# A change to a kernel

A Trainium2 kernel in raw Bass. Each change is traced through the code before it is run; then its result is given, and at the end why.

## The inputs

From the reference program:

~~~python
D_MODEL = 1024
BATCH = 1
SEQ = 512
DEPTH = 2
CHUNK = 64
Q_BLOCK = 128
EPS = 1e-6
N_A = (DEPTH + 1) // 2
N_B = DEPTH - N_A
D_FF = 2816
S5_GROUP = 16
S5_GROUPS = D_MODEL // S5_GROUP
S5_STATE = 64
S5_DT_MIN = 1e-3
S5_DT_MAX = 1e-1
MLA_HEADS = 8
NOPE_DIM = 128
ROPE_DIM = 64
V_DIM = 128
Q_LORA = 256
KV_LORA = 128
ROPE_BASE = 10000.0
kernel_name = "yoco_s5_mla_macaron_trunk"
~~~

The reference program's inputs, by name, type and shape:

~~~text
x: float32 [1, 512, 1024]
positions: int32 [1, 512]
norm_gains: float32 [2, 3, 1024]
ffn_w_in: float32 [2, 2, 1024, 5632]
ffn_w_out: float32 [2, 2, 2816, 1024]
s5_lambda_re: float32 [1, 64, 64]
s5_lambda_im: float32 [1, 64, 64]
s5_log_step: float32 [1, 64]
s5_b_re: float32 [1, 64, 64, 16]
s5_b_im: float32 [1, 64, 64, 16]
s5_c_re: float32 [1, 64, 16, 64]
s5_c_im: float32 [1, 64, 16, 64]
s5_d: float32 [1, 1024]
s5_w_glu: float32 [1, 1024, 2048]
kv_in_norm: float32 [1024]
w_dkv: float32 [1024, 192]
kv_latent_norm: float32 [128]
w_ukv: float32 [128, 2048]
mla_w_dq: float32 [1, 1024, 256]
mla_q_norm: float32 [1, 256]
mla_w_uq: float32 [1, 256, 1536]
mla_w_o: float32 [1, 1024, 1024]
final_norm: float32 [1024]
~~~

## The kernel

This version passes the check below. Parts that the changes do not touch are left out, as marked.

~~~python
import numpy as np
import concourse.bass as bass
from concourse import mybir
F32 = mybir.dt.float32
F32R = mybir.dt.float32r
I32 = mybir.dt.int32
ALU = mybir.AluOpType
ACT = mybir.ActivationFunctionType
AX = mybir.AxisListType
P = 128
SEQ = 512
D = 1024
DT = D // P
FF = 2816
FT = FF // P
HEADS = 8
QK_SCALE = float(1.0 / np.sqrt(192.0))
EPS = 1e-6
NEG = -3.0e38
GROUPS, GC, ST = 64, 16, 64
T = 8
STEPS = SEQ // T
GB = 8
BLOCKS = GROUPS // GB
# ... lines 25 to 28 left out
M = T + 1
RING = 4
AHEAD = 3
FFN_PACKS = 3 * FT
HALF = FT // 2
FFN0A1 = 0
FFN0A2 = FFN0A1 + 3 * HALF
# ... lines 36 to 44 left out
N_PACKS = FFN1B + FFN_PACKS
N_LOADS = N_PACKS
TILES = {FFN0A1: HALF, FFN0A2: HALF, FFN0B: FT, FFN1A: FT, FFN1B: FT}
# ... lines 48 to 57 stand in the diff
C_LAT, C_QN, C_SGN, C_SGNR, C_INVF = 64, 65, 67, 68, 69
N_COLS = 70
O_B, O_COS, O_SIN, O_C, O_T = 0, 1024, 1536, 2048, 3072
OPS = 4096
def build(nc, xT, wstream, cols, consts, mask, pos, lam, bcd, dskip, out):
    ops_dram = nc.dram_tensor("s5_ops", [BLOCKS, P, OPS], F32, kind="Internal").ap()
    u_dram = nc.dram_tensor("s5_u", [D, T, STEPS], F32, kind="Internal").ap()
    y_dram = nc.dram_tensor("s5_y", [D, T, STEPS], F32, kind="Internal").ap()
    base = (nc.sbuf_base + 31) // 32 * 32
    def at(name, shape, dt, offset):
        return nc.alloc_sbuf_tensor_at(name, shape, dt, offset=base + offset)
    K = 1024
    o_x, o_h, o_g, o_w, o_raw, o_s = 0, 16 * K, 48 * K, 136 * K, 168 * K, 184 * K
    X = at("x_res", [P, DT, SEQ], F32, o_x)
    H = at("h_split", [P, DT, 2, SEQ], F32R, o_h)
    G = at("g_split", [P, FT, 2, SEQ], F32R, o_g)
    W = at("w_split", [P, RING, 2, 1024], F32R, o_w)
    RAW = at("w_raw", [P, RING, 1024], F32, o_raw)
    RSTD = at("rstd", [P, SEQ], F32, o_s)
    GT = at("gate", [P, SEQ], F32, o_s + 2 * K)
    UT = at("up", [P, SEQ], F32, o_s + 4 * K)
    ACC = at("sq_sum", [P, SEQ], F32, o_s + 6 * K)
    SQ = at("sq", [P, 2, SEQ], F32, o_s + 8 * K)
    CN = at("c_kv", [P, SEQ], F32, o_s + 12 * K)
    KR = at("k_rope", [P, SEQ], F32, o_s + 14 * K)
    COS = at("rope_cos", [P, SEQ], F32, o_s + 16 * K)
    SIN = at("rope_sin", [P, SEQ], F32, o_s + 18 * K)
    o_c = o_s + 20 * K
# ... lines 86 to 91 stand in the diff
    t_at = [o_g + HALF * 4 * K]
    def tmp(name, shape, dt=F32):
        t = at(name, shape, dt, t_at[0])
# ... lines 95 to 97 left out
    LAM = tmp("lam", [P, 3, GROUPS])
    PW = tmp("lam_pow", [P, 2, M, GROUPS])
    PWS = tmp("lam_pow_signed", [P, 2, M, GROUPS])
    PA = tmp("u64_pow", [P, 2, 8, GROUPS])
    PB = tmp("u8_pow", [P, 2, 8, GROUPS])
    EC = tmp("e_coef", [P, 2, GROUPS])
# ... lines 104 to 106 left out
    OUTB = tmp("ops_out", [P, 2048])
    DS = tmp("d_skip", [GC, GROUPS])
    DI = tmp("d_eye", [GC, GB, GC])
    TM = tmp("s5_tmp", [P, GB * M * GC])
    KT = at("k_window", [GC, GB, 15, GC], F32, o_s + 6 * K)
    WB = at("b_bar", [P, GB * GC], F32, o_s + 14 * K)
    XB = at("b_bar_swapped", [P, GB * GC], F32, o_s + 14 * K + 512)
    S6 = at("s5_small", [P, 24, GROUPS], F32, o_g + HALF * 4 * K - 24 * GROUPS * 4)
# ... lines 115 to 138 left out
    BK = [nc.alloc_psum_tensor(f"bank{i}", [P, SEQ], F32) for i in range(8)]
    def sem(name):
        return nc.alloc_semaphore(name)
    s_raw = [sem(f"pack_loaded{i}") for i in range(RING)]
    s_const, s_early = sem("const_loaded"), sem("lambda_and_columns_loaded")
    s_xin = [sem(f"x_loaded{i}") for i in range(DT)]
    s_bc, s_cpst, s_pos = sem("bc_loaded"), sem("c_op_stored"), sem("positions_loaded")
    s_opdma, s_jp = sem("ops_stored"), sem("swap_loaded")
# ... lines 147 to 153 left out
    s_hi, s_lo, s_used = sem("pack_hi"), sem("pack_lo"), sem("pack_used")
    s_h_hi, s_h_lo = sem("h_hi"), sem("h_lo")
    s_sq, s_sum, s_ssq = sem("sq_ready"), sem("sq_added"), sem("sum_of_squares")
    s_rcp, s_rstd = sem("rms_reciprocal"), sem("rstd_ready")
    s_gate, s_silu, s_read = sem("gate_scaled"), sem("silu_done"), sem("gate_and_up_read")
    s_g_hi, s_g_lo = sem("g_hi"), sem("g_lo")
    s_acc, s_x = sem("x_acc"), sem("x_updated")
    s_sig, s_glu = sem("glu_sigmoid"), sem("glu_gated")
    s_ch = sem("dve_step")
    s_expo, s_args, s_trig = sem("step_exponentials"), sem("angles_reduced"), sem("sin_cos")
# ... lines 164 to 169 stand in the diff
        "h_norm_ready", "step_input", "step_input_copied", "swapped_input", "z_ready", "swapped_z",
        "state_ready", "y_psum", "y_ready"))
    s_ic, s_zc = sem("input_cos_ready"), sem("state_cos_ready")
    s_warm = sem("zeros_for_warming_up")
    s_sq8, s_gained, s_fin = sem("wide_squares_ready"), sem("x_times_gain"), sem("final_half_tiles")
    s_half, s_half_x, s_half_sq, s_half_ssq, s_half_rcp, s_half_rstd = (sem(n) for n in (
        "last_tile_half", "last_tile_half_added", "last_tile_half_squared", "half_sum_of_squares",
        "half_reciprocal", "half_rstd_ready"))
    s_zero, s_kv_read = sem("state_zeroed"), sem("kv_input_read")
    s_y_hi, s_y_lo = sem("y_hi"), sem("y_lo")
    s_cn, s_cnsq = sem("latent_scaled"), sem("latent_squared")
    s_mm, s_ev_a, s_ev_v = sem("mid_product"), sem("mid_read_act"), sem("mid_read_dve")
    s_qr, s_kro, s_rows = sem("q_turned"), sem("k_rope_copied"), sem("mask_rows_loaded")
    s_cs_hi, s_cs_lo, s_cq_hi, s_cq_lo, s_cqsq, s_cqsum = (sem(n) for n in (
        "latent_hi", "latent_lo", "cq_hi", "cq_lo", "cq_squared", "cq_squares_added"))
    s_scores, s_max, s_exp, s_p, s_tp, s_pt, s_o, s_o_hi, s_o_lo = (sem(n) for n in (
        "scores", "neg_max", "exp_done", "probs_ready", "probs_turned", "probs_t_copied",
        "o_ready", "o_hi", "o_lo"))
    FFNS = [FFN0A1, FFN0A2, FFN0B, FFN1A, FFN1B]
# ... lines 189 to 195 stand in the diff
        return BK[(BASE[stage] + 4 + d % 4) % 8]
    def half_bank(q):
        return out_bank(FFN1B, DT - 1) if q == 0 else in_banks(BASE[FFN1B], 1)[1]
    def out_end(stage, d):
        return divmod(TILES[stage] * (d + 1), 8)
# ... lines 201 to 213 left out
    def tiles_done(stage, j):
        return [d for d in range(DT) if 8 * (j - 1) < TILES[stage] * (d + 1) <= 8 * j]
# ... lines 216 to 222 left out
        ins.then_inc(s_used if m in ENDS else s_mm, 1)
# ... lines 224 to 228 left out
    def wait_read(eng, m):
        if m < MSTAT:
            eng.wait_ge(s_cq_lo, m + 1)
            eng.wait_ge(s_cqsq, m + 1)
        elif MK <= m < MCQ:
            eng.wait_ge(s_ev_a, m - MK + 1)
        else:
            eng.wait_ge(s_ev_v, [MSTAT, *range(MCQ, MID)].index(m) + 1)
    def wait_kv_read(eng, k):
        if k < DT - 1:
            eng.wait_ge(s_kv_read, k + 1)
        else:
# ... lines 241 to 259 stand in the diff
        tt(dr, ar, br, ALU.mult)
        link(tt(di, ai, br, ALU.mult))
        tt(dr, dr, t1, ALU.subtract)
        link(tt(di, di, t2, ALU.add))
    def powers(tt, link, tab, top, t1, t2):
        m = 1
        while m < top:
            q = min(m, top - m)
            bc = [tab[:, ri, m:m + 1, :].broadcast_to([P, q, GROUPS]) for ri in range(2)]
            v1, v2 = (t[:, 0:q * GROUPS].rearrange("p (q g) -> p q g", q=q) for t in (t1, t2))
# ... lines 270 to 275 stand in the diff
        c1 = 6.28125
        c2 = float(np.float32(np.round((2 * np.pi - c1) * 2**21) / 2**21))
        for c in (c1, c2, float(np.float32(2 * np.pi - c1 - c2))):
            link(ts(to_cos, n, -c, None, ALU.mult))
            link(tt(ang, ang, to_cos, ALU.add))
        link(ts(ang, ang, 3.1415925, -3.1415925, ALU.min, ALU.max))
        link(ts(to_cos, ang, 0.0, -2.0, ALU.max, ALU.mult))
        link(tt(to_cos, to_cos, ang, ALU.add))
        return ts(to_cos, to_cos, float(np.pi / 2), None, ALU.add)
    def probs(h, t, first, end):
        return PR[h % 2][:, PR_AT[t] + first:PR_AT[t] + end]
# ... lines 287 to 298 stand in the diff
                dst = ops_dram[k]
                sp.dma_start(dst[:, O_B:O_C], OUTB[:]).then_inc(s_opdma, 16)
# ... lines 301 to 322 stand in the diff
                    r = T - 1 - t
                    sp.dma_start(UY[r * GC:(r + 1) * GC, q * QG:(q + 1) * QG, :],
                                 u_dram[q * QD:(q + 1) * QD, t, :].rearrange("(g c) j -> c g j", c=GC)
                                 ).then_inc(s_uld[q], 16)
            for k in range(N_SLOTS, BLOCKS):
                sp.wait_ge(s_yp, k - N_SLOTS + 1)
                sp.dma_start(op_slot(k), ops_dram[k]).then_inc(s_again[k - N_SLOTS], 16)
            for q in range(QUARTERS):
                sp.wait_ge(s_y, BLOCKS // QUARTERS * (q + 1))
# ... lines 332 to 348 left out
        def _(pool):
            chain = [0]
            def link(ins):
                chain[0] += 1
                ins.then_inc(s_pch, 1)
                pool.wait_ge(s_pch, chain[0])
            tt, ts = nc.gpsimd.tensor_tensor, nc.gpsimd.tensor_scalar
            def sum_squares(n, tiles=DT):
                for k in range(1, tiles):
                    pool.wait_ge(s_sq, SUMS[n] * DT + k + 1)
                    if SUMS[n] * (DT - 1) + k > 1:
# ... lines 360 to 366 stand in the diff
                    return (tab[:, ri, 0:n, block_groups(k)].rearrange("p m g -> p g m").unsqueeze(3)
                            .broadcast_to([P, GB, n, GC]))
                def spread(ap, n):
# ... lines 370 to 385 left out
                tt(tmb, spread(XB[:], T), power(PW, 1, T), ALU.mult).then_inc(s_cp, 1)
                pool.wait_ge(s_cp, k * 3 + 3)
                tt(BP[:], BP[:], tmb, ALU.subtract).then_inc(s_made, 1)
                pool.wait_ge(s_made, k + 1)
                pool.dma_start(ops_dram[k][:, O_C:O_T].rearrange("p (g n) -> p g n", g=GB),
                               CP[:, :, 1:M, :].rearrange("p g m c -> p g (m c)")).then_inc(s_cpst, 16)
            nc.gpsimd.memset(RSTD[:], 0.0).then_inc(s_warm, 1)
            pool.dma_start(ONES[:], consts[0]).then_inc(s_const, 16)
# ... lines 394 to 408 stand in the diff
            pool.dma_start(JP[:], consts[2]).then_inc(s_jp, 16)
            for k in range(N_SLOTS):
                if k == 2:
                    pool.wait_ge(s_used, FFN0A2 + 3 * HALF)
# ... lines 413 to 458 left out
        def _(act):
            def split(stage, j, i=None):
                c = stage + j + AHEAD
                if i is None and c >= N_PACKS:
                    return
                r = c % RING
                turn = c // RING + 1
                if i is None:
                    act.wait_ge(s_raw[r], 16 * turn)
                    if c >= RING:
                        act.wait_ge(s_used, c - RING + 1)
                else:
                    act.wait_ge(s_raw[r], i * 16 + 16 * turn)
                    act.wait_ge(s_used, i * 4 + (c - RING + 1))
                nc.scalar.activation(W[:, r, 0, :], RAW[:, r, :], ACT.Copy).then_inc(s_hi, 1)
            def gate(stage, f):
                F = f + F_BASE[stage]
                act.wait_ge(s_gate, F + 1)
                nc.scalar.activation(GT[:], GT[:], ACT.Silu).then_inc(s_silu, 1)
                act.wait_ge(s_read, F + 1)
                nc.scalar.activation(gt_part(f, 0), GT[:], ACT.Copy).then_inc(s_g_hi, 1)
            def h_hi(k, gains, dst):
                nc.scalar.activation(dst[:, k, 0, :], X[:, k, :], ACT.Identity, scale=col(gains + k)).then_inc(s_h_hi, 1)
            def square(n, k):
                if k >= 3:
                    act.wait_ge(s_sum, SUMS[n] * (DT - 1) + k - 2)
                dst = ACC[:] if k == 0 else SQ[:, k % 2, :]
                nc.scalar.activation(dst, X[:, k, :], ACT.Square).then_inc(s_sq, 1)
            def wide_square(stage, k):
                act.wait_ge(s_x, X_BASE[stage] + k + 1)
                nc.scalar.activation(SQ8[:, k, :], X[:, k, :], ACT.Square).then_inc(s_sq8, 1)
# ... lines 490 to 520 stand in the diff
                if n is not None:
                    root(n)
                gate(stage, 0)
                split(stage, 3)
                ffn_in_loop(stage)
            def ffn_out(stage, follow=None, between=None):
                n = TILES[stage]
                split(stage, 2 * n)
                gate(stage, n - 1)
# ... lines 530 to 554 stand in the diff
            ffn_in(FFN0A1, N_IN0A, 1)
            ffn_out(FFN0A1)
            ffn_in(FFN0A2)
            ffn_out(FFN0A2, lambda d: wide_square(FFN0A2, d))
            act.wait_ge(s_opdma, 16 * OPS_STORES * BLOCKS)
# ... lines 560 to 660 left out
            def soft(h, t):
# ... lines 662 to 666 left out
                nc.scalar.activation(probs(h, t, 0, n), BK[t][:, 0:n], ACT.Exp, bias=STAT[:, 4 + t:5 + t],
                                     scale=QK_SCALE, accum_out=STAT[:, 8 + t:9 + t]).then_inc(s_exp, 1)
# ... lines 669 to 719 left out
        def _(dve):
            chain = [0]
            def link(ins):
                chain[0] += 1
                ins.then_inc(s_ch, 1)
                dve.wait_ge(s_ch, chain[0])
            tt, ts, stt = nc.vector.tensor_tensor, nc.vector.tensor_scalar, nc.vector.scalar_tensor_tensor
            def split(stage, j, i=None):
                c = stage + j + AHEAD
                if i is None and c >= N_PACKS:
                    return
                r = c % RING
                dve.wait_ge(s_hi, c + 1 if i is None else i * 4 + (c + 1))
                tt(W[:, r, 1, :], RAW[:, r, :], W[:, r, 0, :].bitcast(F32), ALU.subtract).then_inc(s_lo, 1)
            def gated(stage, f, par, packs_done):
                F = f + F_BASE[stage]
                gb, ub = in_banks(BASE[stage], par)
                dve.wait_ge(s_used, packs_done)
                if not (isinstance(F, int) and F == 0):
                    dve.wait_ge(s_g_lo, F)
                tt(GT[:], gb[:], RSTD[:], ALU.mult).then_inc(s_gate, 1)
                dve.wait_ge(s_silu, F + 1)
                tt(GT[:], GT[:], ub[:], ALU.mult).then_inc(s_read, 1)
                dve.wait_ge(s_g_hi, F + 1)
                tt(gt_part(f, 1), GT[:], gt_part(f, 0).bitcast(F32), ALU.subtract).then_inc(s_g_lo, 1)
            def h_lo(k, gains, dst, base):
                dve.wait_ge(s_h_hi, base + k + 1)
                stt(dst[:, k, 1, :], X[:, k, :], col(gains + k), dst[:, k, 0, :].bitcast(F32),
                    ALU.mult, ALU.subtract).then_inc(s_h_lo, 1)
            def mean_rcp(n, bank, width=D, dst=RSTD):
# ... lines 750 to 774 stand in the diff
                ar, ai = (PA[:, ri, :, gs].rearrange("p a g -> p g a").unsqueeze(3).broadcast_to([P, GB, 8, 8])
                          for ri in range(2))
                br, bi = (PB[:, ri, :, gs].rearrange("p b g -> p g b").unsqueeze(2).broadcast_to([P, GB, 8, 8])
# ... lines 778 to 785 stand in the diff
                tt(st, ai, br, ALU.mult).then_inc(s_phase, 1)
                dve.wait_ge(s_phase, k * 2 + 1)
# ... lines 788 to 802 stand in the diff
                def chan(ap):
                    return ap.rearrange("p (g c) -> p g c", g=GB)
                wb, xb = chan(BC[:, 0, :]), chan(BC[:, 1, :])
# ... lines 806 to 812 stand in the diff
                dve.wait_ge(s_g_lo, F + 1)
                tt(a1, xb, ei, ALU.mult)
                tt(a2, wb, ei, ALU.mult)
                tt(chan(WB[:]), wb, er, ALU.mult)
                tt(chan(XB[:]), xb, er, ALU.mult).then_inc(s_eb, 1)
                dve.wait_ge(s_eb, k + 1)
# ... lines 819 to 862 stand in the diff
                link(stt(UT[:], out_bank(stage, d)[:], 0.5, RSTD[:], ALU.mult, ALU.mult))
                tt(X[:, d, :], X[:, d, :], UT[:], ALU.add).then_inc(s_x, 1)
                dve.wait_ge(s_x, X_BASE[stage] + d + 1)
            def ffn_out(stage, follow=None, last=True):
                n = TILES[stage]
# ... lines 868 to 879 stand in the diff
                    follow(DT - 2)
                add_ffn(stage, DT - 1)
                if follow:
                    follow(DT - 1)
            dve.wait_ge(s_early, 16 * 2)
            dve.wait_ge(s_expo, 1)
# ... lines 886 to 918 stand in the diff
            mean_rcp(N_S5, BK[BASE[FFN0A2]])
            dve.wait_ge(s_rstd, N_S5 + 1)
            for k in range(DT):
                stt(HN[:, k].rearrange("p t j -> p j t"), X[:, k, :].rearrange("p (j t) -> p j t", t=T),
                    col(G_S5 + k), RSTD[:].rearrange("p (j t) -> p j t", t=T), ALU.mult, ALU.mult).then_inc(s_hn, 1)
            nc.vector.memset(XS[:, :, :, 0:1], 0.0).then_inc(s_zero, 1)
            def scan(k):
# ... lines 926 to 929 left out
                for g in range(GB):
                    ins = nc.vector.tensor_tensor_scan(
# ... lines 932 to 1057 left out
            def scale(h, t):
# ... lines 1059 to 1100 left out
            def final(q, k):
                side = HALVES[q]
                if k == DT - 1:
                    dve.wait_ge(s_half_sq, q + 1)
                    ins = stt(X[:, k, side], X[:, k, side], col(G_FIN + k), RSTD[:, side], ALU.mult, ALU.mult)
                else:
                    dve.wait_ge(s_gained, k + 1)
                    ins = tt(X[:, k, side], X[:, k, side], RSTD[:, side], ALU.mult)
# ... lines 1109 to 1120 left out
        def _(pe):
            mm = nc.tensor.matmul
# ... lines 1123 to 1137 left out
            def stat(n, bank):
                pe.wait_ge(s_sum, (SUMS[n] + 1) * (DT - 1))
                mm(bank[:], ONES[:], ACC[:], start=True, stop=True).then_inc(s_ssq, 1)
# ... lines 1141 to 1158 left out
            def in_tile(stage, f, par, base, src, i=None, between=None):
                for q in range(2):
                    if q and between:
                        between()
# ... lines 1163 to 1176 stand in the diff
                       skip_group_check=True)
                for g in range(GB):
# ... lines 1179 to 1190 stand in the diff
                if between:
                    between()
# ... lines 1193 to 1209 stand in the diff
                    for f in range(n):
                        at, part = divmod(d * n + f, 8)
                        if d == 0:
                            pe.wait_ge(s_g_lo, F + f + 1)
                        if part == 0 or f == 0:
                            pack(first + at)
                        ins = three(out_bank(stage, d)[:], *tile(first + at, part), G[:, f, 0, :], G[:, f, 1, :], f == 0)
                        if part == 7:
                            ins.then_inc(s_used, 1)
                    if part != 7:
# ... lines 1220 to 1232 stand in the diff
                    if d >= 2:
                        wide_stat(n, stage, d - 2)
                return between
# ... lines 1236 to 1372 left out
            def turn(h, t):
                i = 4 * h + t
                pe.wait_ge(s_p, i + 1)
                if i >= 2:
                    pe.wait_ge(s_pt, i - 1)
                for a in range(t + 1):
                    last = nc.tensor.transpose(BK[4 + t % 2][:, a * P:(a + 1) * P], probs(h, t, a * P, (a + 1) * P), EYE[:])
                last.then_inc(s_tp, 1)
# ... lines 1381 to 1447 left out
    def gated(at, w, f0, f1):
        packs = column_packs(w)
        up, n = len(packs) // 2, f1 - f0
        s[at:at + 2 * n:2], s[at + 1:at + 2 * n:2] = packs[f0:f1], packs[up + f0:up + f1]
    for at, layer, i, f0, f1 in ((FFN0A1, 0, 0, 0, HALF), (FFN0A2, 0, 0, HALF, FT), (FFN0B, 0, 1, 0, FT),
                                 (FFN1A, 1, 0, 0, FT), (FFN1B, 1, 1, 0, FT)):
# ... lines 1454 to 1496 left out
    lam = np.stack([states(a["s5_lambda_re"][0]), states(a["s5_lambda_im"][0]),
                    np.broadcast_to(a["s5_log_step"][0], (P, GROUPS))], 1)
# ... lines 1499 to 1518 left out
~~~

## The check

Each version is built for the chip and then run in the instruction-level simulator with its race detector on. The run must end, and the outputs must be finite and agree with the reference within bounds. A version can fail by a data race, a semaphore race, a deadlock, NaN or inf, wrong values, a read of memory that it has not written, or a refusal by the build. The simulator fills memory that was never written with NaN and refuses most reads of bytes that still belong to an earlier tile.

## Change 1, to the kernel above

~~~diff
--- before.py
+++ after.py
@@ -48,10 +48,16 @@
 F_BASE = {FFN0A1: 0, FFN0A2: HALF, FFN0B: FT, FFN1A: 2 * FT, FFN1B: 3 * FT}
 X_BASE = {s: DT * i for i, s in enumerate((FFN0A1, FFN0A2, GLU, FFN0B, FFN1A, WO, FFN1B))}
 H_BASE = {FFN0A1: 0, FFN0B: DT, KVD: 2 * DT, FFN1A: 3 * DT, DQ: 4 * DT, FFN1B: 5 * DT}
-BLOCK_BASE = {FFN0A1: 0, FFN0A2: BLOCKS // 2}
-BLOCK_TURN = {FFN0A1: 1, FFN0A2: 0}
+IN, OUT = range(2)
+S5_STAGES = (FFN0A1, FFN0A2)
+TURN_AT = {(FFN0A1, IN, 4): 0, (FFN0A1, IN, 7): 1, (FFN0A1, IN, 9): 2, (FFN0A1, OUT, 2): 3, (FFN0A1, OUT, 5): 4,
+           (FFN0A2, IN, 2): 5, (FFN0A2, IN, 5): 6, (FFN0A2, IN, 8): 7}
+TAPS_AT = {(FFN0A1, IN, 5): 0, (FFN0A1, IN, 8): 1, (FFN0A1, IN, 10): 2, (FFN0A1, OUT, 3): 3, (FFN0A1, OUT, 6): 4,
+           (FFN0A2, IN, 3): 5, (FFN0A2, IN, 6): 6, (FFN0A2, IN, 9): 7}
+TABLES_AT = {(FFN0A1, IN, 6): 0, (FFN0A1, IN, 9): 1, (FFN0A1, OUT, 1): 2, (FFN0A1, OUT, 4): 3, (FFN0A2, IN, 1): 4,
+             (FFN0A2, IN, 4): 5, (FFN0A2, IN, 7): 6, (FFN0A2, IN, 10): 7}
 N_IN0A, N_S5, N_IN0B, N_KV, N_LAT, N_DQ, N_CQ, N_IN1B, N_FINAL = range(9)
-SUMS = {N_IN0A: 0, N_IN0B: 1, N_KV: 2, N_DQ: 3, N_IN1B: 4, N_FINAL: 5}
+SUMS = {N_IN0B: 0, N_KV: 1, N_DQ: 2, N_IN1B: 3, N_FINAL: 4}
 PE_SUMS = {N_S5: 0}
 HALVES = (slice(0, SEQ // 2), slice(SEQ // 2, SEQ))
 G_IN0A, G_S5, G_IN0B, G_KV, G_IN1A, G_DQ, G_IN1B, G_FIN = (8 * i for i in range(8))
@@ -86,6 +92,7 @@
     COLS = at("cols", [P, N_COLS], F32, o_c)
     ONES = at("ones", [P, P], F32, o_c + 288)
     EYE = at("eye", [P, P], F32, o_c + 800)
+    SQ0 = at("first_sq", [P, DT, SEQ], F32, o_g)
     STAT = at("attn_stat", [P, 32], F32, o_c + 2080)
     R8 = at("r8", [P, GROUPS], F32, o_c + 2208)
     assert base + o_c + 2208 + 4 * GROUPS <= nc.sbuf_top
@@ -164,6 +171,8 @@
     s_cp = sem("c_and_b_steps")
     s_phase, s_window, s_eb = sem("phase_steps"), sem("taps_in_window"), sem("e_times_b")
     s_small, s_tables, s_bbar = sem("coefficients_ready"), sem("power_tables_ready"), sem("b_bar_ready")
+    s_zero_taps = sem("taps_before_zero")
+    s_near, s_sq0, s_sum0 = sem("table_powers_ready"), sem("first_squares"), sem("first_squares_added")
     s_ang, s_rope, s_pch = sem("rope_angles_reduced"), sem("rope_tables_ready"), sem("pool_step")
     s_made, s_turned, s_taps, s_btc = sem("powers_made"), sem("ops_turned"), sem("taps_ready"), sem("b_op_copied")
     s_hn, s_s, s_sc, s_js, s_z, s_jz, s_xs, s_yp, s_y = (sem(n) for n in (
@@ -189,7 +198,7 @@
     BASE = {FFN0A1: 0, FFN0A2: 0, FFN0B: 4, FFN1A: 0, FFN1B: 0}
     OPS_STORES = 1 + T
     def block_groups(k):
-        return slice(k * GB, (k + 1) * GB) if isinstance(k, int) else bass.ds(k * GB, GB)
+        return slice(k * GB, (k + 1) * GB)
     def col(c):
         return COLS[:, c:c + 1] if isinstance(c, int) else COLS[:, bass.ds(c, 1)]
     def out_bank(stage, d):
@@ -241,19 +250,10 @@
             eng.wait_ge(s_used, KVD + 3)
     CONSTS = 3
     def in_turns(eng, stage, turn):
-        end = TILES[stage] // 2 - 1
-        if stage == FFN0A1:
-            turn(stage, 0)
-            turn(stage, 1, 0)
-            with eng.Fori(2, end) as i:
-                turn(stage, i, i + (-1))
-        elif stage == FFN0A2:
-            with eng.Fori(0, end - 1) as i:
-                turn(stage, i, i + BLOCKS // 2)
-            turn(stage, end - 1, BLOCKS - 1)
-        else:
-            with eng.Fori(0, end) as i:
-                turn(stage, i)
+        with eng.Fori(0, TILES[stage] // 2 - 1) as i:
+            turn(stage, i)
+    def turn_banks(place):
+        return BASE[FFN0A1] + (4 if place == IN else 0)
     def cmul(tt, link, dr, di, ar, ai, br, bi, t1, t2):
         tt(t1, ai, bi, ALU.mult)
         tt(t2, ar, bi, ALU.mult)
@@ -270,6 +270,8 @@
             cmul(tt, link, tab[:, 0, m + 1:m + 1 + q, :], tab[:, 1, m + 1:m + 1 + q, :],
                  tab[:, 0, 1:1 + q, :], tab[:, 1, 1:1 + q, :], bc[0], bc[1], v1, v2)
             m += q
+    def squared(tt, link, dst, src, t1, t2):
+        cmul(tt, link, dst[0], dst[1], src[0], src[1], src[0], src[1], t1[:, 0:GROUPS], t2[:, 0:GROUPS])
     def reduced(ts, tt, link, ang, n, to_cos):
         link(ts(n, ang, float(1 / (2 * np.pi)), 12582912.0, ALU.mult, ALU.add))
         link(ts(n, n, -12582912.0, None, ALU.add))
@@ -287,12 +289,13 @@
     with nc.Block() as block:
         @block.sync
         def _(sp):
-            sp.dma_start(LAM[:], lam).then_inc(s_early, 16)
             sp.dma_start(COLS[:], cols).then_inc(s_early, 16)
             for k in range(DT):
                 sp.dma_start(X[:, k, :], xT[k]).then_inc(s_xin[k], 16)
-                if k < RING:
+                if k < 2:
                     sp.dma_start(RAW[:, k, :], wstream[k]).then_inc(s_raw[k], 16)
+            for k in range(2, RING):
+                sp.dma_start(RAW[:, k, :], wstream[k]).then_inc(s_raw[k], 16)
             def store_ops(k):
                 sp.wait_ge(s_taps, k + 1)
                 sp.wait_ge(s_btc, k + 1)
@@ -301,22 +304,21 @@
                 for s in range(T):
                     sp.dma_start(dst[s * GC:(s + 1) * GC, O_T:OPS].rearrange("c (g n) -> c g n", g=GB),
                                  KT[:, :, s:s + T, :].rearrange("c g t d -> c g (t d)")).then_inc(s_opdma, 16)
-            def load_packs(first, end, after=None, block=None):
+            def load_packs(first, end):
                 with sp.Fori(first, end) as i:
                     for r in range(RING):
                         sp.wait_ge(s_lo, i * RING + (r - RING + 1))
                         sp.dma_start(RAW[:, r, :], wstream[i * RING + r]).then_inc(s_raw[r], 16)
-                        if r == after:
-                            store_ops(i + block)
             turns = N_LOADS // RING
             before = (GLU + AHEAD + RING - 1) // RING
-            at = 1
-            for stage, block in BLOCK_BASE.items():
-                turn, slot = divmod(stage + 8 + 2 * AHEAD + 4 * BLOCK_TURN[stage], RING)
-                load_packs(at, turn)
-                at = turn + BLOCKS // 2
-                load_packs(turn, at, slot, block - turn)
-            load_packs(at, before)
+            def store_behind(stage, place, i):
+                return stage + (2 * i + 3 if place == IN else 2 * TILES[stage] + out_end(stage, i)[0] + 1) + AHEAD + RING
+            stores = {store_behind(*at): k for at, k in TABLES_AT.items()}
+            for n in range(RING, before * RING):
+                sp.wait_ge(s_lo, n - RING + 1)
+                sp.dma_start(RAW[:, n % RING, :], wstream[n]).then_inc(s_raw[n % RING], 16)
+                if n in stores:
+                    store_ops(stores[n])
             for q in range(QUARTERS):
                 sp.wait_ge(s_ust[q], 16 * QK)
                 for t in range(T):
@@ -360,7 +362,7 @@
                         pool.wait_ge(s_sum, SUMS[n] * (DT - 1) + k - 1)
                     nc.gpsimd.tensor_tensor(ACC[:], ACC[:], SQ[:, k % 2, :], ALU.add).then_inc(s_sum, 1)
             def make_powers(k):
-                first = isinstance(k, int)
+                first = k == 0
                 def chan(ap):
                     return ap.rearrange("p (g c) -> p g c", g=GB)
                 def power(tab, ri, n):
@@ -394,15 +396,43 @@
             pool.dma_start(EYE[:], consts[1]).then_inc(s_const, 16)
             pool.dma_start(DS[:], dskip).then_inc(s_const, 16)
             pool.dma_start(BC[:], bcd[0]).then_inc(s_bc, 16)
-            sum_squares(N_IN0A)
             for q, v in ((0, 1.0), (1, 0.0)):
                 nc.gpsimd.memset(PW[:, q, 0, :], v)
+                for tab in (PA, PB):
+                    nc.gpsimd.memset(tab[:, q, 0, :], v)
+            pool.wait_ge(s_args, 1)
+            reduced(ts, tt, link, S6[:, 1, :], S6[:, 8, :], S6[:, 3, :]).then_inc(s_args, 1)
+            pool.wait_ge(s_trig, 2)
+            pool.wait_ge(s_expo, 2)
+            link(ts(S6[:, 4, :], S6[:, 4, :], col(C_SGN), None, ALU.mult))
+            tt(PW[:, 0, 1, :], S6[:, 7, :], S6[:, 5, :], ALU.mult)
+            link(tt(PW[:, 1, 1, :], S6[:, 7, :], S6[:, 4, :], ALU.mult))
             pool.wait_ge(s_small, 1)
-            powers(tt, link, PW, T, TM[:, 0:256], TM[:, 256:512])
+            lr, li, nr, ni = LAM[:, 0, :], S6[:, 13, :], S6[:, 14, :], PW[:, 1, 1, :]
+            link(ts(nr, PW[:, 0, 1, :], -1.0, None, ALU.add))
+            tt(S6[:, 17, :], nr, lr, ALU.mult)
+            tt(S6[:, 18, :], ni, li, ALU.mult)
+            tt(S6[:, 19, :], ni, lr, ALU.mult)
+            link(tt(S6[:, 20, :], nr, li, ALU.mult))
+            tt(S6[:, 17, :], S6[:, 17, :], S6[:, 18, :], ALU.add)
+            link(tt(S6[:, 19, :], S6[:, 19, :], S6[:, 20, :], ALU.subtract))
+            tt(EC[:, 0, :], S6[:, 17, :], S6[:, 15, :], ALU.mult)
+            tt(EC[:, 1, :], S6[:, 19, :], S6[:, 15, :], ALU.mult).then_inc(s_tables, 1)
+            t1, t2 = TM[:, 0:256], TM[:, 256:512]
+            powers(tt, link, PW, T, t1, t2)
             link(tt(PWS[:].rearrange("p a m g -> p (a m g)"), PW[:].rearrange("p a m g -> p (a m g)"),
                     col(C_SGN).broadcast_to([P, 2 * M * GROUPS]), ALU.mult))
             make_powers(0)
-            with pool.Fori(1, BLOCKS) as k:
+            u1, u2, u4 = (S6[:, 5, :], S6[:, 4, :]), (S6[:, 9, :], S6[:, 10, :]), (S6[:, 11, :], S6[:, 12, :])
+            squared(tt, link, u2, u1, t1, t2)
+            squared(tt, link, u4, u2, t1, t2)
+            squared(tt, link, (PB[:, 0, 1, :], PB[:, 1, 1, :]), u4, t1, t2)
+            powers(tt, link, PB, 7, t1, t2)
+            squared(tt, link, (PA[:, 0, 1, :], PA[:, 1, 1, :]), (PB[:, 0, 4, :], PB[:, 1, 4, :]), t1, t2)
+            powers(tt, link, PA, 7, t1, t2)
+            nc.gpsimd.memset(TM[:, 0:8], 0.0).then_inc(s_near, 1)
+            pool.wait_ge(s_near, 1)
+            for k in range(1, BLOCKS):
                 make_powers(k)
             pool.wait_ge(s_opdma, 16 * OPS_STORES * BLOCKS)
             pool.wait_ge(s_cpst, 16 * BLOCKS)
@@ -490,31 +520,38 @@
             def root(n, dst=RSTD):
                 act.wait_ge(s_rcp, n + 1)
                 nc.scalar.activation(dst[:], dst[:], ACT.Sqrt).then_inc(s_rstd, 1)
-            def copy_b_op(stage, k):
+            def copy_ops(k, place):
                 act.wait_ge(s_turned, k + 1)
-                if not (isinstance(k, int) and k == 0):
+                if k == 0:
+                    act.wait_ge(s_zero_taps, 1)
+                else:
                     act.wait_ge(s_opdma, k * (16 * OPS_STORES))
-                b = (BASE[stage] + 6) % 8
+                b = turn_banks(place)
                 for q in range(2):
-                    ins = nc.scalar.activation(OUTB[:, O_B + 512 * q:O_B + 512 * (q + 1)], BK[b + q][:], ACT.Copy)
+                    ins = nc.scalar.activation(KT[:, 4 * q:4 * q + 4, T - 1:, :].rearrange("c g t d -> c g (t d)"),
+                                               BK[b + q][0:GC, :].rearrange("c (g n) -> c g n", g=4), ACT.Copy)
+                ins.then_inc(s_window, 1)
+                for q in range(2):
+                    ins = nc.scalar.activation(OUTB[:, O_B + 512 * q:O_B + 512 * (q + 1)], BK[b + 2 + q][:], ACT.Copy)
                 ins.then_inc(s_btc, 1)
-            def ffn_in_turn(stage, i, k=None):
+            def s5_ops(stage, place, i):
+                if (stage, place, i) in TAPS_AT:
+                    copy_ops(TAPS_AT[stage, place, i], place)
+            def ffn_in_turn(stage, i):
                 for a in range(2):
                     split(stage, 4 + 2 * a, i)
                     gate(stage, i * 2 + (1 + a))
-                    if a == 1 and k is not None:
-                        copy_b_op(stage, k)
                     split(stage, 4 + 2 * a + 1, i)
             def ffn_in_loop(stage):
-                n = TILES[stage]
                 nc.scalar.preload_act_table(ACT.Silu)
-                in_turns(act, stage, ffn_in_turn)
-                if n % 2:
-                    split(stage, 2 * n - 2)
-                    gate(stage, n - 2)
-                    split(stage, 2 * n - 1)
-                if stage == FFN0A1:
-                    copy_b_op(stage, BLOCKS // 2 - 1)
+                if stage not in S5_STAGES:
+                    in_turns(act, stage, ffn_in_turn)
+                    return
+                for f in range(1, TILES[stage] - 1):
+                    split(stage, 2 * f + 2)
+                    gate(stage, f)
+                    split(stage, 2 * f + 3)
+                    s5_ops(stage, IN, f)
             def ffn_in(stage, n=None, done=0):
                 for j in range(done, 3):
                     split(stage, j)
@@ -530,25 +567,30 @@
                 if between:
                     between()
                 split(stage, 2 * n + 1)
+                s5_ops(stage, IN, n - 1)
                 for j in range(2, n):
                     split(stage, 2 * n + j)
-                    if follow:
-                        for d in tiles_done(stage, j):
+                    for d in tiles_done(stage, j):
+                        if follow:
                             follow(d)
+                        s5_ops(stage, OUT, d)
                 if follow:
                     follow(DT - 1)
+            act.dma_start(LAM[:], lam).then_inc(s_early, 16)
             act.wait_ge(s_early, 16 * 2)
             nc.scalar.activation(S6[:, 0, :], LAM[:, 2, :], ACT.Exp).then_inc(s_expo, 1)
+            act.wait_ge(s_args, 1)
+            nc.scalar.activation(S6[:, 7, :], S6[:, 6, :], ACT.Exp)
+            nc.scalar.activation(R8[:], S6[:, 6, :], ACT.Exp, scale=float(T)).then_inc(s_expo, 1)
             for k in range(DT):
                 act.wait_ge(s_xin[k], 16)
                 h_hi(k, G_IN0A, H)
-                square(N_IN0A, k)
-                if k < AHEAD:
+                if k < 2:
                     split(FFN0A1, k - AHEAD)
+            split(FFN0A1, 2 - AHEAD)
             split(FFN0A1, 0)
-            act.wait_ge(s_args, 1)
-            nc.scalar.activation(S6[:, 7, :], S6[:, 6, :], ACT.Exp).then_inc(s_expo, 1)
-            nc.scalar.activation(R8[:], S6[:, 6, :], ACT.Exp, scale=float(T)).then_inc(s_expo, 1)
+            for k in range(DT):
+                nc.scalar.activation(SQ0[:, k, :], X[:, k, :], ACT.Square).then_inc(s_sq0, 1)
             act.wait_ge(s_args, 2)
             nc.scalar.activation(S6[:, 4, :], S6[:, 1, :], ACT.Sin).then_inc(s_trig, 1)
             nc.scalar.activation(S6[:, 5, :], S6[:, 3, :], ACT.Sin).then_inc(s_trig, 1)
@@ -750,25 +792,10 @@
                 dve.wait_ge(s_ssq, n + 1)
                 link(ts(dst[:], bank[:], 1.0 / width, EPS, ALU.mult, ALU.add))
                 nc.vector.reciprocal(dst[:], dst[:]).then_inc(s_rcp, 1)
-            t1, t2 = GT[:, 0:256], GT[:, 256:512]
-            def squared(dst, src):
-                cmul(tt, link, dst[0], dst[1], src[0], src[1], src[0], src[1], t1[:, 0:GROUPS], t2[:, 0:GROUPS])
-            def near_powers():
-                dve.wait_ge(s_g_lo, 2)
-                for tab in (PA, PB):
-                    nc.vector.memset(tab[:, 0, 0, :], 1.0)
-                    nc.vector.memset(tab[:, 1, 0, :], 0.0)
-                u1, u2, u4 = (S6[:, 5, :], S6[:, 4, :]), (S6[:, 9, :], S6[:, 10, :]), (S6[:, 11, :], S6[:, 12, :])
-                squared(u2, u1)
-                squared(u4, u2)
-                squared((PB[:, 0, 1, :], PB[:, 1, 1, :]), u4)
-                powers(tt, link, PB, 7, t1, t2)
-            def far_powers():
-                dve.wait_ge(s_g_lo, 3)
-                squared((PA[:, 0, 1, :], PA[:, 1, 1, :]), (PB[:, 0, 4, :], PB[:, 1, 4, :]))
-                powers(tt, link, PA, 7, t1, t2)
-            def block_tables(stage, k, F):
-                if not (isinstance(k, int) and k == 0):
+            def block_tables(k, F):
+                if k == 0:
+                    dve.wait_ge(s_near, 1)
+                else:
                     dve.wait_ge(s_opdma, k * (16 * OPS_STORES))
                 dve.wait_ge(s_g_lo, F + 1)
                 gs = block_groups(k)
@@ -778,8 +805,6 @@
                           for ri in range(2))
                 ct, st, v1, v2 = (ap.rearrange("p (g a b) -> p g a b", g=GB, a=8) for ap in (
                     OUTB[:, O_COS:O_COS + 512], OUTB[:, O_SIN:O_SIN + 512], GT[:], UT[:]))
-                tt(DI[:], DS[:, gs].unsqueeze(2).broadcast_to([GC, GB, GC]),
-                   EYE[0:GC, 0:GC].unsqueeze(1).broadcast_to([GC, GB, GC]), ALU.mult)
                 tt(v1, ai, bi, ALU.mult)
                 tt(v2, ar, bi, ALU.mult)
                 tt(ct, ar, br, ALU.mult)
@@ -788,15 +813,9 @@
                 tt(ct, ct, v1, ALU.subtract)
                 tt(st, st, v2, ALU.add).then_inc(s_phase, 1)
                 dve.wait_ge(s_phase, k * 2 + 2)
-            def block_taps(stage, k):
-                b = (BASE[stage] + 4) % 8
-                dve.wait_ge(s_turned, k + 1)
-                if isinstance(k, int) and k == 0:
-                    nc.vector.memset(KT[:, :, 0:T - 1, :], 0.0)
-                for q in range(2):
-                    ins = nc.vector.tensor_copy(KT[:, 4 * q:4 * q + 4, T - 1:, :].rearrange("c g t d -> c g (t d)"),
-                                                BK[b + q][0:GC, :].rearrange("c (g n) -> c g n", g=4))
-                ins.then_inc(s_window, 1)
+            def block_taps(k):
+                link(tt(DI[:], DS[:, block_groups(k)].unsqueeze(2).broadcast_to([GC, GB, GC]),
+                        EYE[0:GC, 0:GC].unsqueeze(1).broadcast_to([GC, GB, GC]), ALU.mult))
                 dve.wait_ge(s_window, k + 1)
                 tt(KT[:, :, T - 1, :], KT[:, :, T - 1, :], DI[:], ALU.add).then_inc(s_taps, 1)
             def block_b_bar(k, F):
@@ -806,7 +825,7 @@
                 er, ei = (EC[:, ri, block_groups(k)].unsqueeze(2).broadcast_to([P, GB, GC]) for ri in range(2))
                 a1, a2 = chan(GT[:, 0:GB * GC]), chan(GT[:, GB * GC:2 * GB * GC])
                 dve.wait_ge(s_bc, k * 16 + 16)
-                if isinstance(k, int) and k == 0:
+                if k == 0:
                     dve.wait_ge(s_tables, 1)
                 else:
                     dve.wait_ge(s_made, k)
@@ -819,44 +838,39 @@
                 tt(chan(WB[:]), chan(WB[:]), a1, ALU.subtract)
                 tt(chan(XB[:]), chan(XB[:]), a2, ALU.add).then_inc(s_bbar, 1)
                 dve.wait_ge(s_bbar, k + 1)
-            def ffn_in_turn(stage, i, k=None):
-                if isinstance(k, int) and k == 0:
-                    far_powers()
+            def s5_ops(stage, place, i):
+                F = F_BASE[stage] + (i if place == IN else TILES[stage] - 1)
+                if (stage, place, i) in TAPS_AT:
+                    k = TAPS_AT[stage, place, i]
+                    block_taps(k)
+                    if k + 1 < BLOCKS:
+                        block_b_bar(k + 1, F)
+                if (stage, place, i) in TABLES_AT:
+                    block_tables(TABLES_AT[stage, place, i], F)
+            def ffn_in_turn(stage, i):
                 for a in range(2):
-                    f = i * 2 + (1 + a)
                     split(stage, 4 + 2 * a, i)
-                    gated(stage, f, (1 + a) % 2, i * 4 + (stage + 4 + 2 * a))
+                    gated(stage, i * 2 + (1 + a), (1 + a) % 2, i * 4 + (stage + 4 + 2 * a))
                     split(stage, 4 + 2 * a + 1, i)
-                    if stage == FFN0A1 and isinstance(i, int) and i + a == 0:
-                        near_powers()
-                    if k is not None:
-                        if a == 0:
-                            block_tables(stage, k, f + F_BASE[stage])
-                        else:
-                            block_taps(stage, k)
-                            if not (isinstance(k, int) and k == BLOCKS - 1):
-                                block_b_bar(k + 1, f + F_BASE[stage])
             def ffn_in_loop(stage):
-                n = TILES[stage]
-                in_turns(dve, stage, ffn_in_turn)
-                if n % 2:
-                    split(stage, 2 * n - 2)
-                    gated(stage, n - 2, (n - 2) % 2, stage + 2 * n - 2)
-                    split(stage, 2 * n - 1)
-                if stage == FFN0A1:
-                    block_tables(stage, BLOCKS // 2 - 1, n - 2)
-                    block_taps(stage, BLOCKS // 2 - 1)
-                    block_b_bar(BLOCKS // 2, n - 2)
-            def ffn_in(stage, n=None):
-                for j in range(3):
+                if stage not in S5_STAGES:
+                    in_turns(dve, stage, ffn_in_turn)
+                    return
+                for f in range(1, TILES[stage] - 1):
+                    split(stage, 2 * f + 2)
+                    gated(stage, f, f % 2, stage + 2 * f + 2)
+                    split(stage, 2 * f + 3)
+                    if stage == FFN0A1 and f == 1:
+                        block_b_bar(0, f)
+                    s5_ops(stage, IN, f)
+            def ffn_in(stage, n=None, done=0):
+                for j in range(done, 3):
                     split(stage, j)
                 if n is not None:
                     mean_rcp(n, BK[(BASE[stage] + 4) % 8])
                     dve.wait_ge(s_rstd, n + 1)
                 gated(stage, 0, 0, stage + 2)
                 split(stage, 3)
-                if stage == FFN0A1:
-                    block_b_bar(0, 0)
                 ffn_in_loop(stage)
             def add_ffn(stage, d):
                 wait_acc(dve, stage, d)
@@ -868,12 +882,14 @@
                 split(stage, 2 * n)
                 gated(stage, n - 1, (n - 1) % 2, stage + 2 * n)
                 split(stage, 2 * n + 1)
+                s5_ops(stage, IN, n - 1)
                 for j in range(2, n):
                     split(stage, 2 * n + j)
                     for d in tiles_done(stage, j):
                         add_ffn(stage, d)
                         if follow and d >= 1:
                             follow(d - 1)
+                        s5_ops(stage, OUT, d)
                 if not last:
                     return
                 if follow:
@@ -886,33 +902,25 @@
             link(tt(S6[:, 6, :], LAM[:, 0, :], S6[:, 0, :], ALU.mult))
             tt(S6[:, 1, :], LAM[:, 1, :], S6[:, 0, :], ALU.mult).then_inc(s_args, 1)
             dve.wait_ge(s_args, 1)
-            for k in range(DT):
-                h_lo(k, G_IN0A, H, H_BASE[FFN0A1])
-                if k < AHEAD:
-                    split(FFN0A1, k - AHEAD)
-            reduced(ts, tt, link, S6[:, 1, :], S6[:, 8, :], S6[:, 3, :]).then_inc(s_args, 1)
             ts(S6[:, 13, :], LAM[:, 1, :], col(C_SGN), None, ALU.mult)
             tt(S6[:, 15, :], LAM[:, 0, :], LAM[:, 0, :], ALU.mult)
             link(tt(S6[:, 16, :], LAM[:, 1, :], LAM[:, 1, :], ALU.mult))
             link(tt(S6[:, 15, :], S6[:, 15, :], S6[:, 16, :], ALU.add))
-            link(nc.vector.reciprocal(S6[:, 15, :], S6[:, 15, :]))
-            dve.wait_ge(s_trig, 2)
-            link(ts(S6[:, 4, :], S6[:, 4, :], col(C_SGN), None, ALU.mult))
-            tt(PW[:, 0, 1, :], S6[:, 7, :], S6[:, 5, :], ALU.mult)
-            tt(PW[:, 1, 1, :], S6[:, 7, :], S6[:, 4, :], ALU.mult).then_inc(s_small, 1)
-            dve.wait_ge(s_small, 1)
-            lr, li, nr, ni = LAM[:, 0, :], S6[:, 13, :], S6[:, 14, :], PW[:, 1, 1, :]
-            link(ts(nr, PW[:, 0, 1, :], -1.0, None, ALU.add))
-            tt(S6[:, 17, :], nr, lr, ALU.mult)
-            tt(S6[:, 18, :], ni, li, ALU.mult)
-            tt(S6[:, 19, :], ni, lr, ALU.mult)
-            link(tt(S6[:, 20, :], nr, li, ALU.mult))
-            tt(S6[:, 17, :], S6[:, 17, :], S6[:, 18, :], ALU.add)
-            link(tt(S6[:, 19, :], S6[:, 19, :], S6[:, 20, :], ALU.subtract))
-            tt(EC[:, 0, :], S6[:, 17, :], S6[:, 15, :], ALU.mult)
-            tt(EC[:, 1, :], S6[:, 19, :], S6[:, 15, :], ALU.mult).then_inc(s_tables, 1)
+            nc.vector.reciprocal(S6[:, 15, :], S6[:, 15, :]).then_inc(s_small, 1)
+            nc.vector.memset(KT[:, :, 0:T - 1, :], 0.0).then_inc(s_zero_taps, 1)
+            for k in range(DT):
+                h_lo(k, G_IN0A, H, H_BASE[FFN0A1])
+                if k < 2:
+                    split(FFN0A1, k - AHEAD)
+            split(FFN0A1, 2 - AHEAD)
+            split(FFN0A1, 0)
+            for k in range(1, DT):
+                dve.wait_ge(s_sq0, k + 1)
+                if k >= 2:
+                    dve.wait_ge(s_sum0, k - 1)
+                tt(UT[:], SQ0[:, 0, :] if k == 1 else UT[:], SQ0[:, k, :], ALU.add).then_inc(s_sum0, 1)
             dve.wait_ge(s_const, 16 * CONSTS)
-            ffn_in(FFN0A1, N_IN0A)
+            ffn_in(FFN0A1, N_IN0A, 1)
             ffn_out(FFN0A1)
             ffn_in(FFN0A2)
             ffn_out(FFN0A2)
@@ -1163,14 +1171,16 @@
                     c = stage + f * 2 + q
                     pack(c if i is None else i * 4 + c)
                     column(c, in_banks(base, par)[q], src)
-            def turn_block(stage, k):
-                b = (BASE[stage] + 4) % 8
+            def ops_read(n):
+                pe.wait_ge(s_window, n)
+                pe.wait_ge(s_btc, n)
+            def turn_block(k, place):
+                b = turn_banks(place)
                 pe.wait_ge(s_made, k + 1)
-                if isinstance(k, int) and k == 0:
+                if k == 0:
                     pe.wait_ge(s_rcp, N_IN0A + 1)
                 else:
-                    pe.wait_ge(s_taps, k)
-                    pe.wait_ge(s_btc, k)
+                    ops_read(k)
                 for g in range(GB):
                     mm(BK[b + g // 4][0:GC, (g % 4) * P:(g % 4 + 1) * P], BP[:, g, 0, :],
                        CP[:, g, 0:T, :].rearrange("p m c -> p (m c)"), start=(g % 4 == 0), stop=True,
@@ -1179,12 +1189,13 @@
                     last = nc.tensor.transpose(BK[b + 2 + g // 4][:, (g % 4) * P:(g % 4 + 1) * P],
                                                BP[:, g].rearrange("p m c -> p (m c)"), EYE[:])
                 last.then_inc(s_turned, 1)
-            def ffn_in_turn(stage, i, k=None, src=H):
+            def s5_ops(stage, place, i):
+                if (stage, place, i) in TURN_AT:
+                    turn_block(TURN_AT[stage, place, i], place)
+            def ffn_in_turn(stage, i, src=H):
                 for a in range(2):
                     pe.wait_ge(s_read, i * 2 + (F_BASE[stage] + a + 1))
                     in_tile(stage, 2 + a, a, BASE[stage], src, i)
-                    if a == 0 and k is not None:
-                        turn_block(stage, k)
             def ffn_in(stage, src, wait, between=None, after=None):
                 base, n = BASE[stage], TILES[stage]
                 first_pair(stage, base, src, wait)
@@ -1193,17 +1204,18 @@
                 in_tile(stage, 1, 1, base, src)
                 if after:
                     after()
-                in_turns(pe, stage, ffn_in_turn)
-                if n % 2:
-                    pe.wait_ge(s_read, F_BASE[stage] + n - 2)
-                    in_tile(stage, n - 1, (n - 1) % 2, base, src,
-                            between=(lambda: turn_block(stage, BLOCKS // 2 - 1)) if stage == FFN0A1 else None)
+                if stage not in S5_STAGES:
+                    in_turns(pe, stage, ffn_in_turn)
+                    return
+                for f in range(2, n):
+                    pe.wait_ge(s_read, F_BASE[stage] + f - 1)
+                    in_tile(stage, f, f % 2, base, src)
+                    s5_ops(stage, IN, f)
             def ffn_out(stage, between=None, last=True):
                 F, n = F_BASE[stage], TILES[stage]
                 first = stage + 2 * n
-                if stage in BLOCK_BASE:
-                    pe.wait_ge(s_taps, BLOCK_BASE[stage] + BLOCKS // 2)
-                    pe.wait_ge(s_btc, BLOCK_BASE[stage] + BLOCKS // 2)
+                if stage in S5_STAGES:
+                    ops_read(max(k for at, k in TURN_AT.items() if at[:2] == (stage, IN)) + 1)
                 for d in range(DT if last else DT - 1):
                     if d >= 4:
                         pe.wait_ge(s_x, X_BASE[stage] + d - 3)
@@ -1220,13 +1232,16 @@
                         ins.then_inc(s_acc, 1)
                     if between:
                         between(d)
+                    s5_ops(stage, OUT, d)
             pe.wait_ge(s_warm, 1)
             keep_warm(4, RSTD, BK[7])
             def first_stat():
                 pe.wait_ge(s_const, 16 * CONSTS)
-                stat(N_IN0A, BK[4])
+                pe.wait_ge(s_sum0, DT - 1)
+                mm(BK[4][:], ONES[:], UT[:], start=True, stop=True).then_inc(s_ssq, 1)
             ffn_in(FFN0A1, H, lambda k: pe.wait_ge(s_h_lo, H_BASE[FFN0A1] + k + 1), between=first_stat)
             ffn_out(FFN0A1)
+            ops_read(max(k for at, k in TURN_AT.items() if at[:2] == (FFN0A1, OUT)) + 1)
             ffn_in(FFN0A2, H, lambda k: None, after=lambda: pe.wait_ge(s_x, X_BASE[FFN0A1] + DT))
             def stats_behind(n, stage):
                 def between(d):
~~~

### Trace

1. The diff, hunk by hunk.
 - Stage tables: `BLOCK_BASE`/`BLOCK_TURN` give way to `TURN_AT`, `TAPS_AT`, `TABLES_AT`, keyed by (stage, IN/OUT, tile); `SUMS` is renumbered without N_IN0A.
 - New buffer `SQ0` at o_g; new semaphores `s_zero_taps`, `s_near`, `s_sq0`, `s_sum0`.
 - `in_turns` shortened; `turn_banks` gives banks 4 to 7 (IN) or 0 to 3 (OUT); `squared` made shared.
 - SP: LAM load moves to ACT; packs 2 and 3 load after X; an unrolled load loop carries `store_ops`.
 - Pool: angle reduction, coefficients, PA/PB powers move here; the block loop is unrolled.
 - ACT: `copy_ops` writes KT and OUTB; `s5_ops` in the in and out phases; first squares go to SQ0.
 - DVE: block work in `s5_ops`, KT memset early, UT sums SQ0.
 - PE: `ops_read`, `turn_block` by place, first statistic from UT, waits at the start of `ffn_out` and before FFN0A2.

2. SQ0. It is 8 × 2 KiB = 16 KiB at o_g, over G tiles 0 to 3; S6 begins at 44 KiB − 6 KiB = 38 KiB. Does a gate write hit SQ0 before DVE has summed it? The first `gt_part` write needs `s_gate`, which follows `mean_rcp`, which waits `s_ssq`, which PE issues after `pe.wait_ge(s_sum0, DT - 1)` = 7. The sum itself runs k = 1 (`s_sq0` ≥ 2), k = 2 (`s_sum0` ≥ 1), k = 7 (`s_sum0` ≥ 6). UT is overwritten only after that statistic. Closed.

3. S6, shared by DVE, ACT and Pool. The second `s_args` increment is Pool's and follows Pool's wait for the first, so waits for 1 and 2 each have one cause. `s_expo` 2 rides on the R8 activation, behind the S6[7] write on the same engine; the Trainium skill's PSUM page gives ScalarE a strict FIFO queue. S6[13] and S6[15] reach Pool by `s_small`. S6 rows 0 to 7 are overwritten by tile 9's low half (38 to 40 KiB); Pool's last read of them precedes `s_near`, which DVE awaits in `block_tables(0)` at tile 6. Closed.

4. KT covers o_s + 6 KiB to 13.5 KiB, across ACC and SQ. The early memset is safe against the first statistic since that no longer uses ACC or SQ. ACT's first KT write waits `s_zero_taps`, later ones `s_opdma` ≥ 144k. DVE adds DI only after `s_window` ≥ k + 1. Closed.

5. SP's store positions. TABLES (FFN0A1, IN, 6) gives n = 0 + 15 + 3 + 4 = 22; that load waits `s_lo` ≥ 19. DVE at f = 6 has just done `split(stage, 15)`, c = 18, so s_lo reaches 19 and `block_tables(0)` follows. For OUT, d = 1: out_end = 22 // 8 = 2, n = 22 + 3 + 7 = 32, needing 29; DVE's d = 1 comes at j = 3 with c = 28, giving 29. Last: (FFN0A2, IN, 10), n = 33 + 23 + 7 = 63, needing 60; DVE's split there is c = 59. No loop through SP.

6. Which OUT tiles are visited? For n = 11, `tiles_done` over j = 2 to 10 gives d = 0 (11, j 2), 1 (22, j 3), 2 (33, j 5), 3 (44, j 6), 4 (55, j 7), 5 (66, j 9), 6 (77, j 10). Every OUT key used, 1 to 6, is met.

7. Banks. OUT turns use banks 0 to 3; at d = 0 PE has awaited `s_g_lo` for all 11 tiles, so DVE has read them. IN turns in FFN0A2 use banks 4 to 7 after `after` waits all eight `s_x`. Block 0 waits `s_rcp`, so bank 4's statistic is read. No bank conflict seen.

8. Ring waits in the in phase. ACT's `split` waits `act.wait_ge(s_used, c - RING + 1)` with c = j + 3 in FFN0A1. At tile f, `split(stage, 2 * f + 2)` needs s_used ≥ 2f + 2, tile f finished; `split(stage, 2 * f + 3)` needs 2f + 3, so the first pack of tile f + 1 too. At f = 5, 13 packs: pack 12 is tile 6, which PE runs without any wait for taps. At f = 8, 19 packs: pack 18 is tile 9, which PE runs before `turn_block(2)`. Those trips proceed.

9. The last tile, f = 10, lies in ACT's `ffn_out`, in this order: `split(stage, 2 * n)`, `gate(stage, n - 1)`, `split(stage, 2 * n + 1)`, `s5_ops(stage, IN, n - 1)`. The second split has j = 23, c = 26, and waits s_used ≥ 23. The in phase has 22 packs, 0 to 21 (`first = stage + 2 * n` = 22), so the 23rd count is the first out pack.
   `TAPS_AT` has `(FFN0A1, IN, 10): 2`, so ACT's `copy_ops(2, IN)`, the only third increment of `s_window` and `s_btc`, sits behind that wait.

10. Can PE supply pack 22 first? PE's `ffn_out` opens with `ops_read(max(k for at, k in TURN_AT.items() if at[:2] == (stage, IN)) + 1)`. For FFN0A1 the IN keys hold 0, 1 and 2, so it is `ops_read(3)`: `s_window` ≥ 3 and `s_btc` ≥ 3, before the `for d` loop. The increment for pack 22 is `if part == 7: ins.then_inc(s_used, 1)` at d = 0, f = 7, after that wait. So PE awaits ACT's copy of block 2, and ACT awaits PE's first out pack.

11. Does something break the cycle? The one-increment-per-pack count agrees with `gated`, whose `packs_done` at f = 10 is 22, and with Pool's wait for FFN0A2 + 3·HALF = 66. Some pack bookkeeping lines are left out, but none can count pack 22 before its matmuls without spoiling these thresholds. ACT's waits are in queue order, so `copy_ops(2)` cannot pass the split. DVE makes no `s_window` increment any longer; the removed `block_taps` held that. The old code ran its last `copy_b_op` before `ffn_out`, hence no such loop.

12. FFN0A2 for comparison: `ops_read(8)` needs taps 7, at IN 9; ACT's split there needs pack 20 of the stage, tile 10's first, which PE runs before `ffn_out`. That place closes.

13. Weighing: buffers, banks and stores close in the printed lines. The wait cycle ACT (s_used ≥ 23) and PE (s_window ≥ 3) arises on every schedule, at the end of the first FFN half's in phase, before any output. The forecast is a deadlock.

Verdict before the run: it deadlocks (chance of passing: 4 in 100).

### Result

The version failed with a data race.

~~~text
RaceCondition: Single-core race (core 0)
READ(ops_out_78) without proper synchronization with prior op WRITE(ops_out_78) which is DVE instruction #82, but this READ is only synchronized with DVE instructions through #79. The current op is SDMA packets on HWDGE queue of SP (qSPDynamicHW) engines 0,1,2,3,4,5,6,7,8,9,10,11,12,13,14,15 (#32 on engine 0).
Prior Instruction I-2639 : DVE TensorTensor out=[dt.float32@ops_out_78_set+1024:[[2048, 128], [1, 512]]] in=[dt.float32@u64_pow_72_set:[[1024, 128], [1, 8], [64, 8], [0, 8]], dt.float32@u8_pow_73_set:[[1024, 128], [1, 8], [0, 8], [64, 8]]] op=AluOpType.mult 
Current Instruction I-166 :  SP DMACopy wait:S[b_op_copied]>=1 out=[dt.float32@s5_ops_set:[[4096, 128], [1, 2048]]] in=[dt.float32@ops_out_78_set:[[2048, 128], [1, 2048]]] queue=qSPDynamicHW mode=Copy oob_is_err=True cce_op=AluOpType.bypass single_packet=False ant_dge_precooked=True  update:S[ops_stored]+=16
~~~

## Trying a fix

SP's DMA I-166, the `OUTB` store that waits `b_op_copied` >= 1, reads columns that DVE #82 (I-2639) writes: offset 1024 is `O_COS`, so it is `tt(ct, ar, br, ALU.mult)` of `block_tables(0)`. `store_ops` awaits only `s_taps` and `s_btc`. The change put taps 0 at IN 5 and, by `TABLES_AT`, tables 0 at IN 6, so `s_taps` no longer covers the tables. Load 22's wait for `s_lo` >= 19 reaches just the preceding split, #79; v1 and v2 are #80 and #81. SP can await `s_phase` >= 2k + 2, the table's last write, since load 22's position does not prove the tables complete. Steps 9 to 11 hold a second fault: ACT's split awaits pack 22 before `copy_ops(2)`, which PE awaits first. Placing ACT's copy before that split keeps PE's bank guard.

~~~diff
--- before.py
+++ after.py
@@ -299,4 +299,5 @@
             def store_ops(k):
                 sp.wait_ge(s_taps, k + 1)
+                sp.wait_ge(s_phase, 2 * k + 2)
                 sp.wait_ge(s_btc, k + 1)
                 dst = ops_dram[k]
@@ -567,6 +568,6 @@
                 if between:
                     between()
+                s5_ops(stage, IN, n - 1)
                 split(stage, 2 * n + 1)
-                s5_ops(stage, IN, n - 1)
                 for j in range(2, n):
                     split(stage, 2 * n + j)
~~~

Both table halves now precede the store, and the next block's tables await that store, so the `s_phase` and `s_opdma` counts are ordered too. Block 0's tables need no load beyond 22. `copy_ops(2)` needs turn 2 and store 1, both reachable before pack 22, so PE then frees ACT's split. The risk is a later fault that the early race hid, in Pool's left-out lines or the out phase; a pass is more likely than not. Chance of passing: 72 in 100.

The patched version passed the check.

The pass confirms that the two moves together clear the race, and that the run ends without the wait cycle. It was not run on a chip. Neither hunk was tested alone. The `s_phase` wait cures the race by ordering the store behind the tables. ACT's second split at tile 10 now queues behind `copy_ops(2, IN)`. That #79 is the split is inferred.

## Why change 1 failed

A DMA read must be ordered after every write of the bytes it reads; this comes from the message and from the meaning of the code. Before the change DVE ran `block_tables` ahead of `block_taps`, so `s_taps` covered the tables.

The second fault's rule is that no engine may wait for a count that another engine gives only after an increment queued behind that wait. The old code ran its last `copy_b_op` before `ffn_out`.

A chip would be exposed to the race too. The Trainium skill's architecture page says engines synchronize only through semaphores, so the store could carry stale or half-made cos and sin. That was not run.

The trace in hindsight. Step 5 held the evidence and asked only about loops: "that load waits `s_lo` ≥ 19" and, once DVE's split has met it, "`block_tables(0)` follows". It never asked which wait in `store_ops` covers the columns that `block_tables` writes. Comparing `TAPS_AT` with `TABLES_AT` shows taps ahead of tables for all eight blocks. Step 13's "buffers, banks and stores close" was therefore false for `OUTB`.

The cycle of steps 9 to 11 follows from the printed code. The first run did not reach it, since the race at tile 6 comes first, and no run had the cycle without the race. The patched version does not have it: ACT now calls `s5_ops(stage, IN, n - 1)` before `split(stage, 2 * n + 1)`. Step 13 forecast this later fault as the first one met.

To carry over. When a change moves or reorders the producers that feed one store, list each range that the DMA reads and check that a wait ahead of the store on its issuing engine covers every write of that range, since a semaphore raised by the former later producer may no longer imply the other's writes.
